# A change to a kernel

A Trainium2 kernel in raw Bass. Each change is traced through the code before it is run; then its result is given, and at the end why.

## The inputs

From the reference program:

~~~python
D_MODEL = 1024
BATCH = 1
SEQ = 512
DEPTH = 2
CHUNK = 64
Q_BLOCK = 128
EPS = 1e-6
NEG_INF = -1e30
MLA_HEADS = 8
QK_NOPE = 64
QK_ROPE = 32
V_HEAD = 64
Q_LORA = 256
KV_LORA = 128
ROPE_THETA = 10000.0
MLA_WIDTH = MLA_HEADS * V_HEAD
POOL_WINDOWS = (2, 4, 8, 16)
POOL_GROUPS = 4
POOL_GROUP_DIM = 64
POOL_WIDTH = POOL_GROUPS * POOL_GROUP_DIM
POOL_MAX_WIN = 16
SGU_BLOCK = 128
SGU_GROUPS = 4
SGU_GROUP_DIM = 64
SGU_WIDTH = SGU_GROUPS * SGU_GROUP_DIM
CONV_K = 3
CONV_WIDTH = 256
N_BRANCH = 4
D_FF = ((8 * D_MODEL + 3 * 256 - 1) // (3 * 256)) * 256
IN_SIZES = (Q_LORA, KV_LORA, QK_ROPE, POOL_WIDTH, SGU_WIDTH, SGU_WIDTH,
            CONV_WIDTH, CONV_WIDTH, CONV_WIDTH, N_BRANCH * D_MODEL)
IN_WIDTH = sum(IN_SIZES)
DEPTH_2 = 1
GRID_W = 64
CTX_LEN = 256
NA_HEADS = 8
NA_HEAD_DIM = 64
NA_WIN_ROWS = 8
NA_WIN_COLS = 16
GLA_HEADS = 4
GLA_DK = 64
GLA_DV = 128
GLA_GATE_RANK = 16
GLA_GATE_TAU = 16.0
GLA_LOG_ALPHA_MIN = -1.0
GLA_CHUNK = 64
N_MOD = 6
def setup_inputs(seed=0):
    out = dict(first_inputs(seed))
    for name, value in second_inputs(seed + 1).items():
        if name != "x":
            out[name + "_2"] = value
    return out
def setup_inputs(seed=0):
    import zlib
    import numpy as np
    out = dict(_drawn_inputs(seed))
    spreads = {}
    factors = {'g_cq': 7.263,
     'g_ckv': 4.575,
     'ctx_2': 5.787,
     'c_ctx_2': 3.493,
     'b_mod_2': 6.276,
     'norm1_g_2': 8.0,
     'norm2_g_2': 8.0,
     'na_q_norm_g_2': 8.0,
     'na_k_norm_g_2': 8.0,
     'na_rpb_2': 8.0,
     'gla_w_alpha_2': 6.223,
     'gla_b_alpha_2': 4.224,
     'gla_norm_g_2': 8.0,
     'w_branch_na_2': 2.981}
    for name, (base, spread) in spreads.items():
        noise = np.random.default_rng([zlib.crc32(name.encode()), seed]).standard_normal(out[name].shape)
        drawn = base * np.exp(spread * noise) if base else spread * noise
        out[name] = __import__('jax').numpy.asarray(drawn.astype(out[name].dtype))
    for name, factor in factors.items():
        out[name] = (out[name] * factor).astype(out[name].dtype)
    return out
~~~

## The kernel

This version passes the check below. Parts that the changes do not touch are left out, as marked.

~~~python
import numpy as np
import concourse.bass as bass
from concourse import mybir
from contextlib import ExitStack
F32 = mybir.dt.float32
F32R = mybir.dt.float32r
ALU = mybir.AluOpType
ACT = mybir.ActivationFunctionType
AXX = mybir.AxisListType.X
P, S, D, KT, TT = 128, 512, 1024, 8, 4
DEPTH, HEADS, FT, CTX = 2, 8, 22, 256
EPS = 1e-6
SCALE_MLA = (64 + 32) ** -0.5
# ... lines 14 to 20 stand in the diff
    FIRST_USE[_name] = tuple(_t)
    _t = [a + b for a, b in zip(_t, _n)]
BANK_USES = tuple(_t)
# ... lines 24 to 63 left out
C_IDENT, C_ONES, C_ROPE, C_INV, C_WIN, C_EPS, C_MASKQ, C_MASKK, N_CONST = 0, 128, 256, 768, 800, 802, 803, 931, 1059
class Count:
    def __init__(self, sem):
        self.sem, self.base, self.n, self.outer = sem, 0, 0, []
    def inc(self, ins):
        ins.then_inc(self.sem, 1)
# ... lines 70 to 75 left out
    def leave(self, rounds):
        base, n, per = self.outer.pop()
        assert self.n == per, (self.sem, self.n, per)
        self.base, self.n = base, n + per * rounds
def build(nc, io):
    NB = io["weights"].shape[0]
    ctx = ExitStack()
    with ctx:
        top = [((nc.sbuf_base + 63) // 64) * 64]
        def at(name, shape, offset, dt=F32):
            return nc.alloc_sbuf_tensor_at(name, shape, dt, offset=offset)
# ... lines 87 to 100 left out
        const = keep("const", [P, N_CONST])
# ... lines 102 to 105 left out
        mx, negmax, rowsum, rinv = (keep(n, [P, 4]) for n in ("mx", "negmax", "rowsum", "rinv"))
# ... lines 107 to 115 left out
        q_scale_st = keep("q_scale_st", [P, 2, TT])
        root_o, rroot_o = keep("root_o", [P, 16]), keep("rroot_o", [P, 16])
        totals, decay = keep("totals", [P, 4, 8]), keep("decay", [P, 4, 8])
        phase = top[0]
        def region(start):
            pos = [start]
            def put(name, shape, dt=F32):
                t = at(name, shape, pos[0], dt)
                pos[0] += (nbytes(shape) + 63) // 64 * 64
                assert pos[0] <= nc.sbuf_usable_end, (name, pos[0])
                return t
            return put, pos
        mix, mix_end = region(phase)
# ... lines 129 to 135 stand in the diff
        s2, s4 = early("s2", [P, 2, 16 + S]), early("s4", [P, 2, 16 + S])
        pooled = early("pooled", [P, 2, S])
        cq_raw = early("cq_raw", [P, 3, S])
        s_u, s_v = early("s_u", [P, 2, S]), early("s_v", [P, TT, 256])
        cv_c, cv_b = early("cv_c", [P, 2, S]), early("cv_b", [P, 2, S])
        cv_z = early("cv_z", [P, 2, 2 + S])
        rope_scr = early("rope_scr", [64, 2, S])
        late, late_pos = region(mix_end[0])
# ... lines 144 to 154 stand in the diff
        y = at("y", [P, KT, S], act_hi_at)
        mod_acc = at("mod_acc", [P, 32, P], act_lo_at)
        high, _ = region(rows_pos[0] + 2 * FT * S * 4)
        mod_raw = high("mod_raw", [P, 4, 1024])
        root_row_c, rstd_row_c = rows("root_row_c", [P, CTX]), rows("rstd_row_c", [P, CTX])
# ... lines 160 to 184 left out
        bias = lay("bias", [P, 2, 16, 64], 48)
        na_q, na_k = lay("na_q", [P, S], 56), lay("na_k", [P, 768], 58)
        na_prob, na_prob_t = lay("na_prob", [P, 2, 768], 86), lay("na_prob_t", [P, 2, 6, P], 92)
# ... lines 188 to 194 stand in the diff
        def sec(start, n=1):
            return second[:, start:start + n]
        def mod(group, k, n=1):
            return mod_sb[:, group[0], group[1] + k:group[1] + k + n]
        swap = const[:, C_ROPE:C_ROPE + P]
        ident, ones = const[:, C_IDENT:C_IDENT + P], const[:, C_ONES:C_ONES + P]
        rope = const[:, C_ROPE:C_ROPE + S]
        inv16 = const[:, C_INV:C_INV + 32].rearrange("p (c t) -> p c t", c=2)
        eps = const[:, C_EPS:C_EPS + 1]
# ... lines 204 to 208 left out
        bank = [ctx.enter_context(nc.psum_tensor(f"bank{i}", [P, 512], F32)) for i in range(8)]
        def sem(name):
            return ctx.enter_context(nc.semaphore(name))
        const_loaded, params_loaded = sem("const_loaded"), sem("params_loaded")
        x_loaded = [sem(f"x_loaded{k}") for k in range(KT)]
        raw_loaded = [sem("raw_loaded0"), sem("raw_loaded1")]
        hi_split, blocks_split, blocks_done = sem("hi_split"), sem("blocks_split"), sem("blocks_done")
        bank_free = [sem(f"bank_free{b}") for b in range(8)]
        x_ready = sem("x_ready")
        y_sq, y_sum, root_done, spread_done, bc_done = (sem(n) for n in (
            "y_sq", "y_sum", "root_done", "spread_done", "bc_done"))
        x_sq, x_summed, x_root = sem("x_sq"), sem("x_summed"), sem("x_root")
        t_ready, hi_ready, lo_ready = sem("t_ready"), sem("hi_ready"), sem("lo_ready")
        cq_ss, cq_root, cq_spread, cq_bc, cqn_t, cqn_hi, cqn_lo = (sem(n) for n in (
            "cq_ss", "cq_root", "cq_spread", "cq_bc", "cqn_t", "cqn_hi", "cqn_lo"))
        pooled_ready, sv_root, vn_ready, conv_ready, small_done, sgu_ready, br_hi_ready, br_lo_ready, q_rope_ready, \
            k_rope_ready = (sem(n) for n in (
                "pooled_ready", "sv_root", "vn_ready", "conv_ready", "small_done", "sgu_ready", "br_hi_ready",
# ... lines 227 to 232 stand in the diff
        q_rope_done = sem("q_rope_done")
        k_nope_done, dve_step, stored = sem("k_nope_done"), sem("dve_step"), sem("stored")
        cs_loaded, cs_ready, mod_used, mods_done, mod_ready = (sem(n) for n in (
            "cs_loaded", "cs_ready", "mod_used", "mods_done", "mod_ready"))
        mod_loaded = [sem(f"mod_loaded{j}") for j in range(4)]
        g_pre_loaded, ident_placed = sem("g_pre_loaded"), sem("ident_placed")
        ctx_loaded, second_loaded, part_done = sem("ctx_loaded"), sem("second_loaded"), sem("part_done")
        swap_loaded = sem("swap_loaded")
        ctx_squared, ctx_ss, ctx_root, ctx_t, ctx_hi, ctx_lo = (sem(n) for n in ("ctx_squared", "ctx_ss", "ctx_root", "ctx_t", "ctx_hi", "ctx_lo"))
        neg_ready, exp_ready, ln_ready, totals_ready, decay_ready, exps_ready, exp_step, exps_done, kend_ready, \
            qk_ready = (sem(n) for n in (
                "neg_ready", "exp_ready", "ln_ready", "totals_ready", "decay_ready", "exps_ready", "exp_step",
                "exps_done", "kend_ready", "qk_ready"))
        k_rope_2, q_rope_2, k_root, k_spread, q_root, o_root, o_spread, att_ready, y_t, y_hi_ready, y_lo_ready = (
            sem(n) for n in ("k_rope_2", "q_rope_2", "k_root", "k_spread", "q_root", "o_root", "o_spread", "att_ready",
                             "y_t", "y_hi_ready", "y_lo_ready"))
        bias_loaded = [sem("bias_loaded0"), sem("bias_loaded1")]
        na_staged, na_scored, na_negmax, na_prob_ready, na_turned, na_prob_t_ready, na_pv, bias_used = (
            sem(n) for n in ("na_staged", "na_scored", "na_negmax", "na_prob_ready", "na_turned", "na_prob_t_ready",
                             "na_pv", "bias_used"))
        k_squares = sem("k_squares")
# ... lines 254 to 262 left out
        def use(stage, b, k, l):
            return BANK_USES[b] * l + FIRST_USE[stage][b] + k
# ... lines 265 to 294 left out
        def _(pool):
            def split(b, j):
# ... lines 297 to 299 left out
                nc.gpsimd.tensor_tensor(w_lo[:, j, :], w_raw[:, j, :], w_hi[:, j, :].bitcast(F32),
                                        ALU.subtract).then_inc(blocks_split, 1)
# ... lines 302 to 317 left out
        def _(pe):
# ... lines 319 to 330 left out
            def free(b, n):
                pe.wait_ge(bank_free[b], n + 1)
# ... lines 333 to 397 left out
            def ffn(b0, lo0, ordinal, down_ordinal, f0, odd=0, norm=None):
# ... lines 399 to 408 left out
                with pe.Fori(0, 2) as i:
                    for m in range(4):
                        free(m, down_ordinal(m) + i)
                        for part in range(3):
                            pe.wait_ge(f_lo_ready, f0 + 2 + (16 if part < 2 else FT))
                            block_product(b0 + 2 * FT + 12 * i + 3 * m + part, bank[m][:, :], (3 * m + part + odd) % 2,
# ... lines 415 to 426 stand in the diff
                        for j in range(2):
# ... lines 428 to 435 stand in the diff
                                last = product(bank[2 + j][:, :], (3 * pr + odd) % 2, 4 * j + k, at_hi[:, k, :],
                                               at_lo[:, k, :], k == 0, k == 3)
                        last.then_inc(blocks_done, 1)
            def w_out(l, b_out, which, at, odd=0):
                _, _, _, _, m_hi, m_lo, _ = at
                for m in range(KT):
                    free(m % 4, which("out", m % 4, m // 4, l))
# ... lines 443 to 452 left out
            with pe.Fori(0, DEPTH) as l:
# ... lines 454 to 466 left out
                for u, b in ((4, B_PIN[0]), (5, B_PIN[1]), (6, B_SU), (7, B_SU + 1)):
# ... lines 468 to 470 left out
                    if u == 5:
                        for v in range(3):
                            pe.wait_ge(bank_free[v], use("early", v, 0, l) + 2)
# ... lines 474 to 544 left out
                with pe.Fori(0, HEADS // 2) as i:
                    for s in range(2):
                        h = 8 * l + 2 * i + s
                        b0 = BL * l + B_HEAD + 8 * i + 4 * s
                        def nth(b, k):
                            return use("head", b, (2 if b < 3 else 1) * (2 * i + s) + k, l)
# ... lines 551 to 565 stand in the diff
                                last = nc.tensor.transpose(bank[4 + kt][:, (qt - kt) * P:(qt - kt) * P + P],
                                                           prob[:, at_p:at_p + P], ident)
                            last.then_inc(prob_turned, 1)
                        pe.wait_ge(br_lo_ready, 6 * l + 6)
                        take(b0 + 3)
                        for j in range(3):
                            free(j, nth(j, 1))
                            for k in range(2):
# ... lines 574 to 587 stand in the diff
                y_norm_spread(2 * l)
                ffn(BL * l + B_FFN, 16 * l + 8, lambda b: use("ffn", b, 0, l), lambda b: use("down", b, 0, l), FT * l,
                    norm=2 * l + 1)
# ... lines 591 to 697 left out
            def keys_turned(p):
                for d in range(2):
                    c = 2 * d + p
                    keys = la if d == 0 else cum
# ... lines 702 to 866 left out
        def _(act):
            run = nc.scalar.activation
            def evacuated(u, l):
                act.wait_ge(bank_free[u % 4], use("early", u % 4, u // 4, l) + 2)
            def rows_out(n, b0, per):
                run(root[:, 4:5], ones[:, 0:1], ACT.Sqrt)
                for t in range(KT):
# ... lines 874 to 877 left out
                    if t == KT - 1:
                        act.wait_ge(y_sum, 8 * n + 8 + 2)
                        run(root[:, 0:4], bank[7][:, 0:4], ACT.Sqrt, bias=eps, scale=1.0 / D).then_inc(root_done, 1)
                    run(y[:, t, :], bank[m][:, :], ACT.Copy).then_inc(bank_free[m], 1)
# ... lines 882 to 886 left out
            def x_norm(n):
                act.wait_ge(x_summed, 8 * n + 8 + 2)
                run(root_row, bank[7][:, :], ACT.Sqrt, bias=eps, scale=1.0 / D).then_inc(x_root, 1)
            def apply_hi(l):
                for k in range(KT):
                    act.wait_ge(t_ready, 8 * l + k + 1)
                    run(act_hi[:, k, :], tmp[:, k % 4, :], ACT.Copy).then_inc(hi_ready, 1)
            def ffn(b0, ordinal, f0):
                with act.Fori(0, FT // 2) as i:
                    for j in range(2):
# ... lines 897 to 899 left out
                        run(f_hi[:, 2 * i + j, :], tmp[:, 2 + j, :], ACT.Copy).then_inc(f_hi_ready, 1)
            def ffn_scaled(b0, ordinal, f0):
                with act.Fori(0, FT // 2) as i:
                    for j in range(2):
                        act.wait_ge(bank_free[2 * j], ordinal(2 * j) + i + 2)
                        run(tmp[:, j, :], tmp[:, j, :], ACT.Silu).then_inc(silu_done, 1)
                        act.wait_ge(f_ready, f0 + 2 * i + j + 1)
# ... lines 907 to 915 stand in the diff
                        for j in range(2):
                            act.wait_ge(blocks_done, b0 + j + 1)
                            act.wait_ge(bank_free[2 + j], which("bra", 2 + j, 2 * i + pr, l) + 1)
                            run(gates[:, j, :], bank[j][:, :], ACT.Sigmoid).then_inc(bank_free[j], 1)
                        for j in range(2):
                            m = 4 * i + 2 * pr + j
                            act.wait_ge(mrg_ready, 8 * l + m + 1)
                            run(m_hi[:, m, :], tmp[:, 2 + j, :], ACT.Copy).then_inc(mrg_hi_ready, 1)
            act.dma_start(const[:, :], io["const"]).then_inc(const_loaded, 16)
# ... lines 925 to 931 left out
            with act.Fori(0, DEPTH) as l:
# ... lines 933 to 939 left out
                for u in (4, 5):
                    act.wait_ge(blocks_done, BL * l + B_PIN[u - 4] + 1)
                    run(pin[:, u - 4, 16:], bank[u % 4][:, :], ACT.Copy).then_inc(bank_free[u % 4], 1)
                act.wait_ge(cq_ss, l + 1)
                run(root_c[:, 0:4], bank[7][:, 0:4], ACT.Sqrt, bias=eps, scale=1.0 / 256)
                run(root_c[:, 4:8], bank[7][:, 4:8], ACT.Sqrt, bias=eps, scale=1.0 / 128).then_inc(cq_root, 1)
                for u in (6, 7):
                    act.wait_ge(blocks_done, BL * l + B_SU + u - 5)
                    run(s_u[:, u - 6, :], bank[u % 4][:, :], ACT.Copy).then_inc(bank_free[u % 4], 1)
                act.wait_ge(blocks_done, BL * l + B_SV + 2)
                for tt in range(TT):
                    run(cv_b[:, tt // 2, tt % 2 * 256:tt % 2 * 256 + 256], bank[tt][:, 0:256], ACT.Square, accum_out=ss_v[:, tt:tt + 1])
                    run(s_v[:, tt, :], bank[tt][:, 0:256], ACT.Copy).then_inc(bank_free[tt], 1)
                for u in range(8, 12):
                    evacuated(u, l)
                run(root_v[:, :], ss_v[:, :], ACT.Sqrt, bias=eps, scale=1.0 / 256).then_inc(sv_root, 1)
                for j in range(3):
                    act.wait_ge(cqn_t, 3 * l + j + 1)
                    run(br_hi[:, j, :], cq_raw[:, j, :], ACT.Copy).then_inc(cqn_hi, 1)
                for u in (12, 13):
                    act.wait_ge(blocks_done, BL * l + B_CVC + u - 11)
                    run(cv_c[:, u % 2, :], bank[u % 4][:, :], ACT.Copy).then_inc(bank_free[u % 4], 1)
                act.wait_ge(blocks_done, BL * l + B_UQN + 1)
                for m in range(4):
                    u = 16 + m
                    run(q_nope[:, m, :], bank[u % 4][:, :], ACT.Copy).then_inc(bank_free[u % 4], 1)
                for u in (20, 21):
                    act.wait_ge(blocks_done, BL * l + B_CVB + u - 19)
                    run(cv_b[:, u % 2, :], bank[u % 4][:, :], ACT.Copy).then_inc(bank_free[u % 4], 1)
                for m in range(4):
                    u = K_NOPE_USE[m]
                    act.wait_ge(k_nope_done, 4 * l + m + 1)
                    run(k_nope[:, m, :], bank[u % 4][:, :], ACT.Copy).then_inc(bank_free[u % 4], 1)
# ... lines 973 to 977 left out
                for j in range(2):
                    act.wait_ge(conv_ready, 2 * l + j + 1)
                    run(br_hi[:, 4 + j, :], tmp[:, j, :], ACT.Copy).then_inc(br_hi_ready, 1)
                for c in range(2):
# ... lines 982 to 986 left out
                    run(br_hi[:, c, :], tmp[:, 2 + c, :], ACT.Copy).then_inc(br_hi_ready, 1)
                for c in range(2):
                    act.wait_ge(sgu_ready, 4 * l + 2 * c + 2)
                    run(br_hi[:, 2 + c, :], s_u[:, c, :], ACT.Copy).then_inc(br_hi_ready, 1)
                with act.Fori(0, HEADS // 2) as i:
                    for s in range(2):
                        h = 8 * l + 2 * i + s
                        b0 = BL * l + B_HEAD + 8 * i + 4 * s
                        def sigmoid(j):
                            act.wait_ge(blocks_done, b0 + j + 1)
                            run(gate[:, j, :], bank[j][:, :], ACT.Sigmoid).then_inc(bank_free[j], 1)
# ... lines 998 to 1001 left out
                        for qt in range(TT):
                            keys, at_p = (qt + 1) * P, qt * (qt + 1) // 2 * P
                            act.wait_ge(negmax_ready, 4 * h + qt + 1)
                            run(prob[:, at_p:at_p + keys], bank[4 + qt][:, 0:keys], ACT.Exp,
                                bias=negmax[:, qt:qt + 1], scale=SCALE_MLA,
                                accum_out=rowsum[:, qt:qt + 1]).then_inc(prob_ready, 1)
                        sigmoid(1)
# ... lines 1009 to 1016 stand in the diff
                    act.wait_ge(x_ready, 16 * l + 8 + k + 1)
                    run(act_hi[:, k, :], resid[:, k, :], ACT.Copy, scale=col(G_PRE_FFN, k)).then_inc(hi_ready, 1)
# ... lines 1019 to 1021 left out
                ffn_scaled(BL * l + B_FFN, lambda b: use("ffn", b, 0, l), FT * l)
# ... lines 1023 to 1031 left out
            run(root_row_c[:, :], bank[6][:, 0:CTX], ACT.Sqrt, bias=eps, scale=1.0 / D).then_inc(ctx_root, 1)
# ... lines 1033 to 1078 left out
            for j, c in enumerate((0, 2, 1, 3)):
                start, end = (cum, la) if c < 2 else (la, cum)
                act.wait_ge(exps_ready, j + 1)
                run(k_inv[:, c, :], start[:, c, 0:S], ACT.Exp, scale=-1.0).then_inc(exp_step, 1)
# ... lines 1083 to 1173 left out
        def _(dve):
# ... lines 1175 to 1177 left out
            def did(ins):
                step.inc(ins)
                dve.wait_ge(step.sem, step.value())
# ... lines 1181 to 1192 left out
            def y_norm(n):
# ... lines 1194 to 1196 left out
                v.tensor_tensor(spread[:, 0:4, :], bank[7][:, P:2 * P].unsqueeze(1).to_broadcast([P, 4, P]),
                                rroot[:, 0:4].unsqueeze(2).to_broadcast([P, 4, P]), ALU.mult).then_inc(spread_done, 1)
# ... lines 1199 to 1203 left out
            def x_norm(n):
                dve.wait_ge(step.sem, x_norm_later(n))
# ... lines 1206 to 1218 left out
            def add_rows(gains, x0, then=None):
# ... lines 1220 to 1226 left out
                for k in range(KT):
                    following = scaled(k + 1) if k < KT - 1 else None
                    dve.wait_ge(step.sem, there)
# ... lines 1230 to 1235 left out
            def ffn_scaled(rstd_there, b0, ordinal, f0):
                with dve.Fori(0, FT // 2) as i:
                    for j in range(2):
                        dve.wait_ge(blocks_done, b0 + 4 * i + 2 * j + 1)
                        dve.wait_ge(f_lo_ready, f0 + 2 * i + j + 1)
                        dve.wait_ge(step.sem, rstd_there)
# ... lines 1242 to 1250 left out
                        v.tensor_tensor(f_lo[:, 2 * i + j, :], tmp[:, 2 + j, :], f_hi[:, 2 * i + j, :].bitcast(F32),
                                        ALU.subtract).then_inc(f_lo_ready, 1)
            def ffn(b0, ordinal, f0):
                with dve.Fori(0, FT // 2) as i:
                    for j in range(2):
# ... lines 1256 to 1260 left out
                        dve.wait_ge(f_hi_ready, f0 + 2 * i + j + 1)
                        v.tensor_tensor(f_lo[:, 2 * i + j, :], tmp[:, 2 + j, :], f_hi[:, 2 * i + j, :].bitcast(F32),
# ... lines 1263 to 1272 stand in the diff
                        for j in range(2):
                            m = 4 * i + 2 * pr + j
                            n = which("bra", 2 + j, 2 * i + pr, l)
                            dve.wait_ge(blocks_done, b0 + 3)
                            dve.wait_ge(bank_free[j], which("bra", j, 2 * i + pr, l) + 2)
# ... lines 1278 to 1283 left out
                        for j in range(2):
                            m = 4 * i + 2 * pr + j
                            dve.wait_ge(mrg_hi_ready, 8 * l + m + 1)
                            v.tensor_tensor(m_lo[:, m, :], tmp[:, 2 + j, :], m_hi[:, m, :].bitcast(F32),
                                            ALU.subtract).then_inc(mrg_lo_ready, 1)
            def modulation(l, t):
                for u in range(3 * t, 3 * t + 3):
# ... lines 1291 to 1293 left out
                    for k in (2 * j, 2 * j + 1):
                        raw = mod_raw[:, j, k % 2 * 512:k % 2 * 512 + 512]
                        for who in ((1, 0) if g == 0 else (0,)):
                            sums, to = bank[4 + who][:, :], (8 * g if who == 0 else 24) + 4 * half
                            if k > 0:
                                dve.wait_ge(step.sem, mod_there[who])
# ... lines 1300 to 1303 left out
                            else:
                                ins = v.scalar_tensor_tensor(sums, raw, cs[:, who, k:k + 1], bank[4 + who][:, :],
# ... lines 1306 to 1308 left out
                    dve.wait_ge(step.sem, mod_there[0])
# ... lines 1310 to 1314 left out
            v.memset(mx[:, :], 0.0).then_inc(acc_ready, 1)
# ... lines 1316 to 1323 left out
            for j in range(2):
                v.memset(negmax[:, j:j + 1], 0.0).then_inc(f_lo_ready, 1)
                v.memset(rinv[:, j:j + 1], 0.0).then_inc(mrg_lo_ready, 1)
# ... lines 1327 to 1332 left out
            with dve.Fori(0, DEPTH) as l:
                step.enter(l, PER_LAYER)
                dve.wait_ge(x_ready, 16 * l + 8)
                def evacuated(u):
                    dve.wait_ge(bank_free[u % 4], use("early", u % 4, u // 4, l) + 2)
# ... lines 1338 to 1340 left out
                did(v.memset(w_sgu[64:128, :, 0:64], 0.0))
                v.memset(pin[:, :, 0:16], 0.0)
                did(v.memset(cv_z[:, :, 0:2], 0.0))
# ... lines 1344 to 1346 left out
                    .then_inc(bank_free[3], 1)
                evacuated(3)
# ... lines 1349 to 1354 stand in the diff
                for u in (4, 5):
                    evacuated(u)
                did(v.tensor_tensor(s2[:, :, 1:], pin[:, :, 1:], pin[:, :, :-1], ALU.add))
                did(v.tensor_tensor(s4[:, :, 3:], s2[:, :, 3:], s2[:, :, 1:-2], ALU.add))
                did(v.tensor_tensor(s2[:, 1, 7:], s4[:, 1, 7:], s4[:, 1, 3:-4], ALU.add))
                did(v.tensor_tensor(s4[:, 1, 15:], s2[:, 1, 15:], s2[:, 1, 7:-8], ALU.add))
# ... lines 1361 to 1432 left out
                with dve.Fori(0, HEADS // 2) as i:
# ... lines 1434 to 1436 left out
                    dve.wait_ge(br_lo_ready, 6 * l + 6)
                    for s in range(2):
                        h = 8 * l + 2 * i + s
                        b0 = BL * l + B_HEAD + 8 * i + 4 * s
                        half = slice(64 * s, 64 * s + 64)
                        m = 2 * i + s
                        v.tensor_copy(q_st[64:96, s, :], q_rope[32 * s:32 * s + 32, i, :])
                        v.tensor_copy(q_st[0:64, s, :], q_nope[half, i, :])
                        v.tensor_copy(k_st[0:64, s, :], k_nope[half, i, :]).then_inc(staged, 1)
                        for qt in range(TT):
                            dve.wait_ge(scored, 4 * h + qt + 1)
                            did(v.tensor_reduce(mx[:, qt:qt + 1], bank[4 + qt][:, 0:(qt + 1) * P], AXX, ALU.max))
# ... lines 1449 to 1459 stand in the diff
                            n = use("head", j, 2 * (2 * i + s) + 1, l)
                            dve.wait_ge(bank_free[j], n + 1)
                            if j == 0:
                                dve.wait_ge(acc_ready, h + 1)
                            dst = acc[:, m, :] if j == 0 else tmp[:, j, :]
                            v.tensor_tensor(dst, gate[:, j, :], bank[j][:, :], ALU.mult).then_inc(bank_free[j], 1)
                            dve.wait_ge(bank_free[j], n + 2)
                            if j == 1:
                                did(v.tensor_tensor(acc[:, m, :], acc[:, m, :], tmp[:, j, :], ALU.add))
# ... lines 1469 to 1479 stand in the diff
                y_squares(2 * l)
                for m in range(4):
                    dve.wait_ge(bank_free[m], use("out", m, 0, l) + 3)
                y_norm(2 * l)
                def rows_low(k):
                    dve.wait_ge(hi_ready, 8 * (2 * l + 1) + k + 1)
                    v.scalar_tensor_tensor(act_lo[:, k, :], resid[:, k, :], col(G_PRE_FFN, k),
                                           act_hi[:, k, :].bitcast(F32), ALU.mult, ALU.subtract).then_inc(lo_ready, 1)
# ... lines 1488 to 1492 left out
                for m in range(4):
                    dve.wait_ge(bank_free[m], use("down", m, 0, l) + 3)
# ... lines 1495 to 1510 left out
            def apply_mod(a, gain, shift):
                def low(k):
                    dve.wait_ge(hi_ready, 8 * a + k + 1)
                    v.scalar_tensor_tensor(act_lo[:, k, :], tmp[:, k % 4, :], mod(shift, k),
                                           act_hi[:, k, :].bitcast(F32), ALU.add, ALU.subtract).then_inc(lo_ready, 1)
# ... lines 1516 to 1529 left out
            for k in range(KT):
                dve.wait_ge(ctx_hi, k + 1)
                v.scalar_tensor_tensor(hc_lo[:, k, :], ctx_n[:, k, :], mod(M_SHIFT1C, k),
                                       hc_hi[:, k, :].bitcast(F32), ALU.add, ALU.subtract).then_inc(ctx_lo, 1)
# ... lines 1534 to 1602 left out
            for p in range(2):
                if p == 1:
                    ready(dve, "o1")
                for d in range(2):
# ... lines 1607 to 1612 left out
                    for n in order:
# ... lines 1614 to 1617 left out
                        ins = v.scalar_tensor_tensor(
# ... lines 1619 to 1662 left out
            for h in range(4):
                dve.wait_ge(y_hi_ready, h + 1)
                ins = v.tensor_tensor(y_lo[:, h, :], o_gla[:, h, :], y_hi[:, h, :].bitcast(F32), ALU.subtract)
# ... lines 1666 to 1668 left out
            with dve.Fori(0, 2) as i:
                step.enter(i, NA_STEPS)
                for pr in range(2):
# ... lines 1672 to 1674 left out
                    v.tensor_copy(q_scale_st[:, :, :].rearrange("p s t -> p (s t)"), q_scale_pairs[:, 2 * i + pr, :])\
                        .then_inc(na_staged, 1)
                    dve.wait_ge(na_staged, 2 * i + pr + 1)
                    for s in range(2):
                        h = 4 * i + 2 * pr + s
                        dve.wait_ge(bias_loaded[s], 32 * i + 16 * pr + 16)
                        did(v.tensor_tensor(bias[:, s, :, :], bias[:, s, :, :],
                                            sec(S_COL, 64).unsqueeze(1).to_broadcast([P, 16, 64]), ALU.add))
                        for qt in range(TT):
                            prob, scale = na_prob[:, qt % 2, :], q_scale_st[:, s, qt:qt + 1]
                            dve.wait_ge(na_scored, 4 * h + qt + 1)
                            dve.wait_ge(na_turned, 4 * h + qt + 1)
                            ins = v.scalar_tensor_tensor(
                                prob[:, 0:S].rearrange("p (u k) -> p u k", u=8),
                                bank[4 + 2 * (qt % 2)][:, :].rearrange("p (u k) -> p u k", u=8), scale,
                                bias[:, s, 7 - 2 * qt:15 - 2 * qt, :], ALU.mult, ALU.add)
                            if qt == 3:
                                ins.then_inc(bias_used, 1)
                                dve.wait_ge(bias_used, h + 2)
                            did(v.tensor_scalar(prob[:, S:], bank[5 + 2 * (qt % 2)][:, 0:CTX], scale, None, ALU.mult))
                            did(v.tensor_reduce(mx[:, qt:qt + 1], prob, AXX, ALU.max))
                            v.tensor_scalar(negmax[:, qt:qt + 1], mx[:, qt:qt + 1], -1.0, None, ALU.mult)\
                                .then_inc(na_negmax, 1)
                            if s == 1 and qt == 3:
                                for j, b in ((0, 2), (1, 0)):
                                    m = 4 * i + 2 * pr + j
                                    dve.wait_ge(blocks_done, b0 + 3)
# ... lines 1702 to 1843 left out
def constants():
# ... lines 1845 to 1852 left out
    for g, w in enumerate((2, 4, 8, 16)):
        rows = slice(64 * (g % 2), 64 * (g % 2) + 64)
# ... lines 1855 to 1862 stand in the diff
    from concourse.bass_utils import run_bass_kernel_spmd
    a = {k: np.asarray(v) for k, v in inputs.items()}
    arrays = {
# ... lines 1866 to 1868 left out
        "const": constants(),
# ... lines 1870 to 1885 left out
~~~

## The check

Each version is built for the chip and then run in the instruction-level simulator with its race detector on. The run must end, and the outputs must be finite and agree with the reference within bounds. A version can fail by a data race, a semaphore race, a deadlock, NaN or inf, wrong values, a read of memory that it has not written, or a refusal by the build. The simulator fills memory that was never written with NaN and refuses most reads of bytes that still belong to an earlier tile. The race detector takes semaphore waits and drains, with what follows from them, as order. Queue order serves between TensorE's matmuls and transposes, except in the row-tile case below; on another engine it does not order a compute instruction's write after an earlier compute instruction's read, whatever the distance. It also counts as data races, when nothing orders them, two engines on one PSUM bank and 32-partition quadrant, reads included; two matmuls from different row tiles of one tiling mode into one bank and quadrant; and two Pool instructions in which different Q7 cores both read or both write the same 16 partitions, the cores being counted from each operand's start partition. A wait on an engine's compute instruction covers its earlier compute instructions. Most reads of SBUF or PSUM bytes last written under another tensor's name are refused, padding included.

## Change 1, to the kernel above

~~~diff
--- before.py
+++ after.py
@@ -14,7 +14,7 @@
 BL = 140
 B_CQ, B_KR, B_PIN, B_SU, B_SV, B_CVC, B_CVX, B_CVB = 0, (3, 5), (4, 6), 7, 9, 11, 13, 16
 B_UQN, B_UQR, B_UKV, B_HEAD, B_BRA, B_OUT, B_FFN, B_DOWN = 15, 18, 19, 20, 52, 64, 72, 116
-USES = [("early", (10, 10, 10, 10)), ("head", (16, 16, 16, 8)), ("turn", (1, 1, 1, 1)), ("bra", (4, 4, 4, 4)),
+USES = [("early", (10, 10, 10, 10)), ("head", (16, 16, 16, 4)), ("bra", (4, 4, 4, 4)),
         ("out", (2, 2, 2, 2)), ("ffn", (11, 11, 11, 11)), ("down", (2, 2, 2, 2))]
 FIRST_USE, _t = {}, [0, 0, 0, 0]
 for _name, _n in USES:
@@ -129,7 +129,7 @@
         q_nope, k_nope = mix("q_nope", [P, 4, S]), mix("k_nope", [P, 4, S])
         v_tok = mix("v_tok", [P, TT, 8, 64])
         q_rope = mix("q_rope", [64, 4, S])
-        k_st = mix("k_st", [96, 2, S])
+        k_st = mix("k_st", [100, 2, S])
         br_hi, br_lo = mix("br_hi", [P, 6, S], F32R), mix("br_lo", [P, 6, S], F32R)
         early, _ = region(mix_end[0])
         pin = early("pin", [P, 2, 16 + S])
@@ -144,11 +144,11 @@
         acc = late("acc", [P, KT, S])
         gate = late("gate", [P, 3, S])
         mrg_at = late_pos[0]
-        q_st = late("q_st", [96, 2, S])
-        prob, prob_t = late("prob", [P, 1280]), late("prob_t", [P, 1280])
-        o_tok = late("o_tok", [P, TT, S])
+        prob, prob_t = late("prob", [P, 1280]), late("prob_t", [P, 2, 1280])
+        q_st = at("q_st", [100, 2, S], (nc.sbuf_usable_end - 4096) // 64 * 64)
+        oa_hi, oa_lo = at("oa_hi", [P, 4, S], phase, F32R), at("oa_lo", [P, 4, S], phase + 8192, F32R)
         merge, _ = region(mrg_at)
-        mrg_hi, mrg_lo = at("mrg_hi", [P, KT, S], phase, F32R), merge("mrg_lo", [P, KT, S], F32R)
+        mrg_hi, mrg_lo = at("mrg_hi", [P, KT, S], phase + 16384, F32R), merge("mrg_lo", [P, KT, S], F32R)
         rows, rows_pos = region(phase)
         f_hi = at("f_hi", [P, FT, S], rows_pos[0], F32R)
         f_lo = at("f_lo", [P, FT, S], rows_pos[0] + FT * S * 4, F32R)
@@ -188,7 +188,7 @@
         gate_2 = lay("gate_2", [P, 3, S], 98)
         o_hi, o_lo = lay("o_hi", [P, 4, S], 0, F32R), lay("o_lo", [P, 4, S], 8, F32R)
         mrg_hi_2, mrg_lo_2 = lay("mrg_hi_2", [P, KT, S], 40, F32R), lay("mrg_lo_2", [P, KT, S], 56, F32R)
-        merge_1 = (br_hi, br_lo, gate, acc, mrg_hi, mrg_lo, o_tok)
+        merge_1 = (oa_hi, oa_lo, gate, acc, mrg_hi, mrg_lo, None)
         merge_2 = (o_hi, o_lo, gate_2, acc_2, mrg_hi_2, mrg_lo_2, o_tok_2)
         v_na_heads = v_na[:, :, :].rearrange("p t (h d) -> p t h d", h=8)
         q_scale_pairs = q_scale[:, :, :].rearrange("p (m s) t -> p m (s t)", s=2)
@@ -227,6 +227,7 @@
                 "br_lo_ready", "q_rope_ready", "k_rope_ready"))
         staged, scored, negmax_ready, prob_ready, prob_turned, prob_t_ready, pv_done, acc_ready = (sem(n) for n in (
             "staged", "scored", "negmax_ready", "prob_ready", "prob_turned", "prob_t_ready", "pv_done", "acc_ready"))
+        prob_normed, oa_hi_ready, masks_ready = sem("prob_normed"), sem("oa_hi_ready"), sem("masks_ready")
         turned, turn_hi, mrg_ready, mrg_hi_ready, mrg_lo_ready = (sem(n) for n in (
             "turned", "turn_hi", "mrg_ready", "mrg_hi_ready", "mrg_lo_ready"))
         silu_done, f_ready, f_hi_ready, f_lo_ready = (sem(n) for n in ("silu_done", "f_ready", "f_hi_ready", "f_lo_ready"))
@@ -415,12 +416,14 @@
                                           f_hi, f_lo, range(8 * part, min(8 * part + 8, FT)), part == 0, part == 2)
             def merging(l, b_bra, which, at, odd=0):
                 at_hi, at_lo, _, _, _, _, rows_in = at
-                pe.wait_ge(bank_free[3], which("turn", 3, 0, l) + 1)
-                for f in range(4):
-                    free(f, which("turn", f, 0, l))
-                    for tt in range(TT):
-                        last = nc.tensor.transpose(bank[f][:, tt * P:tt * P + P], rows_in[:, tt, f * P:f * P + P], ident)
-                    last.then_inc(turned, 1)
+                if rows_in is not None:
+                    pe.wait_ge(bank_free[3], which("turn", 3, 0, l) + 1)
+                    for f in range(4):
+                        free(f, which("turn", f, 0, l))
+                        for tt in range(TT):
+                            last = nc.tensor.transpose(bank[f][:, tt * P:tt * P + P], rows_in[:, tt, f * P:f * P + P],
+                                                       ident)
+                        last.then_inc(turned, 1)
                 with pe.Fori(0, 2) as i:
                     for pr in range(2):
                         b0 = b_bra + 6 * i + 3 * pr
@@ -428,8 +431,11 @@
                             free(j, which("bra", j, 2 * i + pr, l))
                             full(b_bra + 6 * i + 3 * pr + j, bank[j][:, :], (3 * pr + j + odd) % 2)
                         take(b0 + 2)
-                        for f in range(4):
-                            pe.wait_ge(bank_free[f], which("turn", f, 0, l) + 2)
+                        if rows_in is not None:
+                            for f in range(4):
+                                pe.wait_ge(bank_free[f], which("turn", f, 0, l) + 2)
+                        else:
+                            pe.wait_ge(bank_free[3], which("head", 3, 3, l) + 2)
                         for j in range(2):
                             free(2 + j, which("bra", 2 + j, 2 * i + pr, l))
                             for k in range(4):
@@ -551,15 +557,16 @@
                         free(0, nth(0, 0))
                         full(b0, bank[0][:, :], 0)
                         pe.wait_ge(staged, h + 1)
+                        if s == 0:
+                            pe.wait_ge(masks_ready, 2 * l + 2)
                         for qt in range(TT):
-                            out, keys = bank[4 + qt], (qt + 1) * P
-                            mm(out[:, 0:keys], q_st[:, s, qt * P:keys], k_st[:, s, 0:keys], start=True, stop=False)
-                            mm(out[:, qt * P:keys], const[0:1, C_MASKQ:C_MASKQ + P], const[0:1, C_MASKK:C_MASKK + P],
-                               start=False, stop=True).then_inc(scored, 1)
+                            keys = (qt + 1) * P
+                            mm(bank[4 + qt][:, 0:keys], q_st[:, s, qt * P:keys], k_st[:, s, 0:keys],
+                               start=True, stop=True).then_inc(scored, 1)
                         for j in (1, 2):
                             free(j, nth(j, 0))
                             full(b0 + j, bank[j][:, :], j % 2)
-                        pe.wait_ge(prob_ready, 4 * h + 4)
+                        pe.wait_ge(prob_normed, h + 1)
                         for kt in range(TT):
                             for qt in range(kt, TT):
                                 at_p = qt * (qt + 1) // 2 * P + kt * P
@@ -574,14 +581,14 @@
                                 last = product(bank[j][:, :], 1, 2 * j + k, br_hi[:, 2 * j + k, :],
                                                br_lo[:, 2 * j + k, :], k == 0, k == 1)
                         last.then_inc(blocks_done, 1)
-                        free(3, nth(3, 0))
-                        pe.wait_ge(prob_t_ready, 4 * h + 4)
-                        for qt in range(TT):
-                            for kt in range(qt + 1):
-                                at_t = (kt * TT - kt * (kt - 1) // 2 + qt - kt) * P
-                                last = mm(bank[3][:, qt * 64:qt * 64 + 64], prob_t[:, at_t:at_t + P],
-                                          v_tok[:, kt, 2 * i + s, :], start=(kt == 0), stop=(kt == qt))
-                        last.then_inc(pv_done, 1)
+                    free(3, use("head", 3, i, l))
+                    pe.wait_ge(prob_t_ready, 32 * l + 8 * i + 8)
+                    for kt in range(TT):
+                        at_t = (kt * TT - kt * (kt - 1) // 2) * P
+                        for s in range(2):
+                            last = mm(bank[3][64 * s:64 * s + 64, kt * P:S], v_tok[:, kt, 2 * i + s, :],
+                                      prob_t[:, s, at_t:at_t + (TT - kt) * P], start=(kt == 0), stop=(kt == TT - 1))
+                    last.then_inc(pv_done, 1)
                 merging(l, BL * l + B_BRA, use, merge_1)
                 w_out(l, BL * l + B_OUT, use, merge_1)
                 y_norm_sums(2 * l)
@@ -907,9 +914,10 @@
                         run(f_hi[:, 2 * i + j, :], tmp[:, 2 + j, :], ACT.Copy).then_inc(f_hi_ready, 1)
             def merging(l, b_bra, which, at):
                 at_hi, _, gates, _, m_hi, _, _ = at
-                for f in range(4):
-                    act.wait_ge(turned, 4 * l + f + 1)
-                    run(at_hi[:, f, :], bank[f][:, :], ACT.Copy).then_inc(turn_hi, 1)
+                if at[6] is not None:
+                    for f in range(4):
+                        act.wait_ge(turned, f + 1)
+                        run(at_hi[:, f, :], bank[f][:, :], ACT.Copy).then_inc(turn_hi, 1)
                 with act.Fori(0, 2) as i:
                     for pr in range(2):
                         b0 = b_bra + 6 * i + 3 * pr
@@ -1009,8 +1017,10 @@
                         sigmoid(2)
                         for kt, at_t in ((1, 512), (2, 896)):
                             act.wait_ge(prob_turned, 4 * h + kt + 1)
-                            run(prob_t[:, at_t:at_t + (TT - kt) * P], bank[4 + kt][:, 0:(TT - kt) * P],
+                            run(prob_t[:, s, at_t:at_t + (TT - kt) * P], bank[4 + kt][:, 0:(TT - kt) * P],
                                 ACT.Copy).then_inc(prob_t_ready, 1)
+                    act.wait_ge(pv_done, 4 * l + i + 1)
+                    run(oa_hi[:, i, :], bank[3][:, :], ACT.Copy).then_inc(oa_hi_ready, 1)
                 merging(l, BL * l + B_BRA, use, merge_1)
                 rows_out(2 * l, BL * l + B_OUT, 1)
                 for k in range(KT):
@@ -1263,10 +1273,11 @@
                                         ALU.subtract).then_inc(f_lo_ready, 1)
             def merging(l, b_bra, which, at):
                 at_hi, at_lo, gates, sums, m_hi, m_lo, _ = at
-                for f in range(4):
-                    dve.wait_ge(turn_hi, 4 * l + f + 1)
-                    v.tensor_tensor(at_lo[:, f, :], bank[f][:, :], at_hi[:, f, :].bitcast(F32), ALU.subtract)\
-                        .then_inc(bank_free[f], 1)
+                if at[6] is not None:
+                    for f in range(4):
+                        dve.wait_ge(turn_hi, f + 1)
+                        v.tensor_tensor(at_lo[:, f, :], bank[f][:, :], at_hi[:, f, :].bitcast(F32), ALU.subtract)\
+                            .then_inc(bank_free[f], 1)
                 with dve.Fori(0, 2) as i:
                     for pr in range(2):
                         b0 = b_bra + 6 * i + 3 * pr
@@ -1349,6 +1360,12 @@
                 for s in range(2):
                     last = v.tensor_tensor(k_st[64:96, s, :], rope_scr[0:32, 0, :], rope_scr[0:32, 1, :], ALU.add)
                 last.then_inc(k_rope_ready, 1)
+                for st, row in ((q_st, C_MASKQ), (k_st, C_MASKK)):
+                    for s in range(2):
+                        last = v.tensor_tensor(st[96:100, s, :].rearrange("p (b t) -> p b t", b=TT),
+                                               const[96:100, 96:100].unsqueeze(2).to_broadcast([4, TT, P]),
+                                               const[96:100, row:row + P].unsqueeze(1).to_broadcast([4, TT, P]), ALU.mult)
+                    last.then_inc(masks_ready, 1)
                 dve.wait_ge(cq_root, l + 1)
                 did(v.reciprocal(rroot_c[:, :], root_c[:, :]))
                 v.tensor_copy(spread[:, :, :], rroot_c[:, :].unsqueeze(2).to_broadcast([P, 8, P])).then_inc(cq_spread, 1)
@@ -1449,11 +1466,14 @@
                             v.tensor_scalar(negmax[:, qt:qt + 1], mx[:, qt:qt + 1], -SCALE_MLA, None, ALU.mult)\
                                 .then_inc(negmax_ready, 1)
                         dve.wait_ge(prob_ready, 4 * h + 4)
-                        dve.wait_ge(bank_free[3], use("head", 3, 2 * i + s, l) + 1)
                         did(v.reciprocal(rinv[:, :], rowsum[:, :]))
+                        for qt in range(TT):
+                            rows_q = prob[:, qt * (qt + 1) // 2 * P:(qt + 1) * (qt + 2) // 2 * P]
+                            last = v.tensor_scalar(rows_q, rows_q, rinv[:, qt:qt + 1], None, ALU.mult)
+                        last.then_inc(prob_normed, 1)
                         for kt, at_t in ((0, 0), (3, 1152)):
                             dve.wait_ge(prob_turned, 4 * h + kt + 1)
-                            v.tensor_copy(prob_t[:, at_t:at_t + (TT - kt) * P], bank[4 + kt][:, 0:(TT - kt) * P])\
+                            v.tensor_copy(prob_t[:, s, at_t:at_t + (TT - kt) * P], bank[4 + kt][:, 0:(TT - kt) * P])\
                                 .then_inc(prob_t_ready, 1)
                         dve.wait_ge(blocks_done, b0 + 4)
                         for j in range(3):
@@ -1469,11 +1489,9 @@
                             if j == 2:
                                 v.tensor_tensor(acc[:, m, :], acc[:, m, :], tmp[:, j, :], ALU.add)\
                                     .then_inc(acc_ready, 1)
-                        dve.wait_ge(pv_done, h + 1)
-                        v.tensor_tensor(o_tok[:, :, :].rearrange("p t (h d) -> p t h d", h=8)[:, :, m, :],
-                                        bank[3][:, 0:256].rearrange("p (t d) -> p t d", t=TT),
-                                        rinv[:, :].unsqueeze(2).to_broadcast([P, TT, 64]), ALU.mult)\
-                            .then_inc(bank_free[3], 1)
+                    dve.wait_ge(oa_hi_ready, 4 * l + i + 1)
+                    v.tensor_tensor(oa_lo[:, i, :], bank[3][:, :], oa_hi[:, i, :].bitcast(F32), ALU.subtract)\
+                        .then_inc(bank_free[3], 1)
                     step.leave(HEADS // 2)
                 merging(l, BL * l + B_BRA, use, merge_1)
                 dve.wait_ge(mrg_lo_ready, 8 * l + 8 + 2)
@@ -1855,8 +1873,8 @@
         c[rows, C_INV + 16 * (g // 2):C_INV + 16 * (g // 2) + 16] = 1.0 / np.minimum(t + 1, w)
         c[rows, C_WIN + g // 2] = 1.0 / w
     c[:, C_EPS] = EPS
-    c[0, C_MASKQ:C_MASKQ + 64] = -1e30
-    c[0, C_MASKK + 64:C_MASKK + 128] = 1.0
+    c[96:100, C_MASKQ:C_MASKQ + 64] = -1e30
+    c[96:100, C_MASKK + 64:C_MASKK + 128] = 1.0
     return c
 def kernel(**inputs):
     from concourse import bacc
~~~

### Trace

1. Hunks in the diff's order.
 - USES: "head" for bank 3 falls from 8 to 4, and "turn" goes.
 - k_st grows to 100 rows. prob_t doubles to [P, 2, 1280]. q_st moves to the end of SBUF. oa_hi and oa_lo are at phase and phase+8192. mrg_hi moves to phase+16384. o_tok goes.
 - merge_1 takes oa_hi, oa_lo and None.
 - New semaphores: prob_normed, oa_hi_ready, masks_ready.
 - PE merging skips turns when `rows_in` is None.
 - PE heads: the mask is folded into the score matmul, the wait becomes prob_normed, and PV moves outside the s loop into bank 3, 64 partitions per s.
 - ACT: turned counts from 0, prob_t is indexed by s, and oa_hi is copied per pair.
 - DVE: turn_hi counts from 0, mask rows are built, prob is normalised in place, and oa_lo is made per pair.
 - Constants: mask rows go to partitions 96 to 99.

2. Bank counts. With bank 3 "head" = 4, PV waits `free(3, use("head", 3, i, l))` and oa_lo increments bank_free[3] once per i, giving 4 per layer. Merging waits `use("head", 3, 3, l) + 2`, which is the release of use 3. The counts agree. Turns now happen only in the second block, once, so `turned >= f + 1` fits a semaphore starting at 0.

3. Space. mix is 8192·4 + 4096 + 2·12288 = 61440 B. early adds 3·4224 + 4096 + 6144 + 4·4096 + 4160 + 4096 = 47552, ending at phase+108992. late is 61440 + 16384 + 6144 + 5120 + 10240 = 99328. q_st takes the last 4096 B. The early allocations already had to end inside SBUF, so q_st starts no lower than rope_scr, the last 4096 B of early. rope_scr has only partitions 0 to 63, while the masks use 96 to 99, so the early mask write harms nothing there. Rows 0 to 95 are written only in the heads, after waits on br_lo_ready. Prob and prob_t end below q_st. The absolute end cannot be formed, but this relation needs none.

4. Mask values. `const[96:100, 96:100]` is a 4x4 identity, since C_IDENT is 0. Row 96+b of q_st holds -1e30 in the first 64 columns of block b only; k_st row 96+b holds 1.0 in the last 64 of block b. For qt=2, only row 98 is nonzero in q, and it meets k only in block 2, so the diagonal mask is right. Other products are ±0. Both inputs and the output start at partition 96, which is legal. PE waits `masks_ready >= 2*l + 2`, and each layer increments twice: closed.

5. Overlays. oa_hi[:, i] covers q_nope[:, i], and oa_lo[:, i] covers k_nope[:, i]. Both halves are read by DVE before staged for s=1; PE waits on staged, then pv_done, then ACT writes. The order holds, and later i slices stay intact. mrg_hi covers v_tok and q_rope (16384 to 32768), written after the last pv_done; k_st begins at 32768. mrg_lo covers prob and prob_t (83968 to 100352), and DVE has passed oa_hi_ready by then.

6. PV shapes. at_t is 0, 512, 896, 1152. Output partitions 64s to 64s+63 and columns kt·128 to 511 suit the causal sum. start at kt=0 covers all 512 columns for each s, in its own quadrants. The Trainium skill's PSUM page makes the bits clear per bank and quadrant, so the interleaved s groups do not harm each other. All contractions use 128 rows, one row tile.

7. Normalising. prob slices are 0:128, 128:384, 384:768, 768:1280. `did(v.reciprocal...)` orders rinv, and PE waits `prob_normed >= h + 1`, which implies prob_ready. The next head's exp waits on negmax_ready, which follows scored, which follows the transposes: ordered.

8. Removed waits. The old code had, per head, PE `wait_ge(prob_t_ready, 4 * h + 4)` before PV, and DVE `wait_ge(pv_done, h + 1)`. Now prob_t_ready is waited on once per pair, at `32*l + 8*i + 8`. Does anything still protect banks 4 to 7 between s=0 and s=1? Take l=0, i=0.
 - h=0: PE transposes into banks 4 to 7 and prob_turned reaches 4. ACT, after sigmoid(2), waits for 2 and 3 and copies banks 5 and 6 to prob_t. DVE copies banks 4 and 7.
 - PE then does the three branch products, needing bank_free[0..2] from the sigmoids only.
 - h=1: PE waits free(0), which is DVE's product for h=0, then `staged >= 2`, then writes scores to bank 4 and to bank 5 with `start=True`.
 
9. Does staged=2 imply the ACT copies of banks 5 and 6? DVE at h=0 waits on prob_turned 1 and 4, blocks_done b0+4, bank_free[j] n+1 and its own steps. The n+1 value for j=2 comes from sigmoid(2), which ACT issues before the two copies. acc_ready is DVE's own. No DVE wait inside the s loop names prob_t_ready or a later ACT increment. DVE's own copies of banks 4 and 7 precede staging; ACT's are not covered.

10. Could PE get it otherwise? Between the transposes of h=0 and the score matmul of h=1 its waits are `br_lo_ready`, `free`, those inside `full` and `take`, staged, and masks for s=0 only. The bodies of full and take are left out; their visible partners are the weight blocks, split on Pool. ACT lines 998 to 1001 are also left out, but whatever they signal for h=1 would have to be waited on before this score. The printed lines show no such wait. So the ACT read of bank 5 (kt=1, h=0) and PE's write of bank 5 (qt=1, h=1) are unordered, likewise bank 6. The PSUM page demands a semaphore guard per bank and quadrant.

11. Between pairs (s=1 to the next i) the total of 8 does cover all copies, so only the s=0 to s=1 step is open. The two halves of prob_t are separate, so that buffer itself is safe within a pair.

12. Weighing. Masks, overlays, counts and PV hold. The lost per-head wait leaves banks 5 and 6 unordered between ACT and PE in every pair, from the first one on. In time the copies probably finish during the branch products, so values may come out right, but a detector that works on waits should report it. The forecast is a data race at head 1's scores; the remaining doubt is the unprinted helper waits.

Verdict before the run: it fails with a data race (chance of passing: 12 in 100).

### Result

The version was refused by the build.

~~~text
AssertionError: a register-held lhsT / LDWEIGHTS address is not supported with float32 operands
  line 1901, in kernel: build(nc, io)
  line 318, in build: @block.tensor
  line 589, in _: last = mm(bank[3][64 * s:64 * s + 64, kt * P:S], v_tok[:, kt, 2 * i + s, :],
~~~

## Trying a fix

The build refuses line 589: with float32 operands, `lhsT` may not have a register-held address. Change 1 swapped the PV operands, so `v_tok[:, kt, 2 * i + s, :]`, formerly moving, became stationary, and `i` is the `Fori` register. A fixed tile must supply the values: DVE copies each head's into `v_st` before its `prob_t` copies, so the wait for `32 * l + 8 * i + 8` covers both copies, and `oa_hi_ready` protects reuse. `v_st` takes phase+99328 to 101376; `q_st` starts at phase+104896 or later. Two more faults were hidden. `prob, scale = na_prob` makes `prob` local to the whole DVE function, so the new `rows_q` line reads it unbound; an alias in `build` supplies it. Step 9's fault gets a per-head wait.

~~~diff
--- before.py
+++ after.py
@@ -146,4 +146,6 @@
         mrg_at = late_pos[0]
         prob, prob_t = late("prob", [P, 1280]), late("prob_t", [P, 2, 1280])
+        prob_mla = prob
+        v_st = late("v_st", [P, TT, 2, 64])
         q_st = at("q_st", [100, 2, S], (nc.sbuf_usable_end - 4096) // 64 * 64)
         oa_hi, oa_lo = at("oa_hi", [P, 4, S], phase, F32R), at("oa_lo", [P, 4, S], phase + 8192, F32R)
@@ -560,4 +562,5 @@
                         if s == 0:
                             pe.wait_ge(masks_ready, 2 * l + 2)
+                        pe.wait_ge(prob_t_ready, 4 * h)
                         for qt in range(TT):
                             keys = (qt + 1) * P
@@ -587,5 +590,5 @@
                         at_t = (kt * TT - kt * (kt - 1) // 2) * P
                         for s in range(2):
-                            last = mm(bank[3][64 * s:64 * s + 64, kt * P:S], v_tok[:, kt, 2 * i + s, :],
+                            last = mm(bank[3][64 * s:64 * s + 64, kt * P:S], v_st[:, kt, s, :],
                                       prob_t[:, s, at_t:at_t + (TT - kt) * P], start=(kt == 0), stop=(kt == TT - 1))
                     last.then_inc(pv_done, 1)
@@ -1469,7 +1472,8 @@
                         did(v.reciprocal(rinv[:, :], rowsum[:, :]))
                         for qt in range(TT):
-                            rows_q = prob[:, qt * (qt + 1) // 2 * P:(qt + 1) * (qt + 2) // 2 * P]
+                            rows_q = prob_mla[:, qt * (qt + 1) // 2 * P:(qt + 1) * (qt + 2) // 2 * P]
                             last = v.tensor_scalar(rows_q, rows_q, rinv[:, qt:qt + 1], None, ALU.mult)
                         last.then_inc(prob_normed, 1)
+                        v.tensor_copy(v_st[:, :, s, :], v_tok[:, :, m, :])
                         for kt, at_t in ((0, 0), (3, 1152)):
                             dve.wait_ge(prob_turned, 4 * h + kt + 1)
~~~

The stationary address is now fixed and the alias is bound in `build`, so the build should get past both lines. `v_tok` is visible to DVE through ACT's `prob_ready`. The added wait for `4 * h` asks only for earlier heads' copies, so it cannot deadlock. Left-out users of the bytes under `v_st` and `q_st`, and the still unrun mask and overlay lines, are the remaining risks. Chance of passing: 72 in 100.

The patched version passed the check.

The pass confirms that the `v_st` copy, the alias and the wait together clear the check, and the patch cures the refusal; it was not run on a chip. No run tested the alias or the wait alone, so neither hidden fault is proven apart. That `v_tok` is visible to DVE rests on its left-out writer. The patch gives up 2048 bytes per partition and one DVE copy per head. At `s == 0` the pair's wait already covers `4 * h`.

## Why change 1 failed

The message gives the rule: a float32 stationary operand needs an address that no register holds. That a moving operand may follow a loop register is shown by the removed call, which passed the check in the kernel before the change. Before the change, `prob_t[:, at_t:at_t + P]` stood in the stationary place, indexed by Python numbers alone, and that protected the call. The values, indexed by the register, only streamed past.

On a chip. The build refuses this version, so no program exists and nothing reaches a chip.

The trace in hindsight. Step 6 went wrong. It checked output rows, columns, start flags and contraction size, but not which operand had become stationary. Its stated figures hold, but step 12's claim that PV holds is false for this reason. The removed call beside the added one shows the swap. The score matmul meets the rule: its lhsT, `q_st[:, s, qt * P:keys]`, has a static address.

Step 7 missed a second build fault, in the new read of `prob` on DVE. It checked the slices and the waits but not the name, which the same function assigns further down. The refusal in the PE block came first.

The race of steps 8 to 10 follows from the printed waits, but no run showed it alone, and the left-out helpers and lines 998 to 1001 could hold another wait. The patched version orders those accesses with `pe.wait_ge(prob_t_ready, 4 * h)`. Step 12 ranked the race first, although the build comes before any race detector.

To carry over. When a change swaps or re-indexes the operands of a float32 matmul inside a register loop, check whether the address of its lhsT depends on a register. When a function body gains a read of an outer name, look for any assignment to that name in the same function.
